# A change to a kernel

A Trainium2 kernel in Tile. Each change is traced through the code before it is run; then its result is given, and at the end why.

## The inputs

From the reference program:

~~~python
D_MODEL = 1024
BATCH = 1
SEQ = 256
DEPTH = 2
GRID_W = 64
CTX_LEN = 256
N_EVEN = (DEPTH + 1) // 2
N_ODD = DEPTH // 2
MLA_HEADS = 8
QK_NOPE_DIM = 64
QK_ROPE_DIM = 32
QK_HEAD_DIM = QK_NOPE_DIM + QK_ROPE_DIM
V_HEAD_DIM = 64
Q_LORA_RANK = 384
KV_LORA_RANK = 256
QK_SCALE = QK_HEAD_DIM ** -0.5
ROPE_BASE = 10000.0
BLOCK_Q = 128
CONV_GROUPS = 8
CONV_GROUP_DIM = 64
CONV_DIM = CONV_GROUPS * CONV_GROUP_DIM
CONV_WIDTH = 3
CONV_OFFSET = Q_LORA_RANK + KV_LORA_RANK + QK_ROPE_DIM
IN_PROJ_DIM = CONV_OFFSET + 3 * CONV_DIM
MIX_OUT_DIM = MLA_HEADS * V_HEAD_DIM + CONV_DIM
FOURIER_GROUPS = 4
FOURIER_GROUP_DIM = D_MODEL // FOURIER_GROUPS
D_FF = ((8 * D_MODEL + 3 * 256 - 1) // (3 * 256)) * 256
EPS = 1e-6
DEPTH_2 = 1
MIX_WIDTH = D_MODEL
HEAD_DIM = 64
ATTN_WIDTH = MIX_WIDTH // 2
N_Q_HEADS = ATTN_WIDTH // HEAD_DIM
N_KV_HEADS = 2
KV_GROUP = N_Q_HEADS // N_KV_HEADS
KV_WIDTH = N_KV_HEADS * HEAD_DIM
WINDOW = 128
ATTN_BLOCK = 128
LRU_BLOCKS = 8
LRU_C = 8.0
def setup_inputs(seed=0):
    out = dict(first_inputs(seed))
    for name, value in second_inputs(seed + 1).items():
        if name != "x":
            out[name + "_2"] = value
    return out
def setup_inputs(seed=0):
    import zlib
    import numpy as np
    out = dict(_drawn_inputs(seed))
    spreads = {}
    factors = {'ctx': 2.976,
     'norm2_g': 2.867,
     'q_norm_g': 8.0,
     'kv_norm_g': 8.0,
     'q_gain': 8.0,
     'k_gain': 8.0,
     'g_mix_2': 3.084,
     'conv_b_2': 16.395,
     'b_rg_a_2': 64.0,
     'b_rg_x_2': 63.091,
     'sinks_2': 64.0,
     'g_attn_out_2': 25.178,
     'g_lru_out_2': 26.847,
     'b_router_2': 44.168,
     'b_gu_2': 60.262,
     'b_down_2': 64.0,
     'b_ada_2': 2.77,
     'g_ffn_2': 8.0}
    for name, (base, spread) in spreads.items():
        noise = np.random.default_rng([zlib.crc32(name.encode()), seed]).standard_normal(out[name].shape)
        drawn = base * np.exp(spread * noise) if base else spread * noise
        out[name] = __import__('jax').numpy.asarray(drawn.astype(out[name].dtype))
    for name, factor in factors.items():
        out[name] = (out[name] * factor).astype(out[name].dtype)
    return out
~~~

## The kernel

This version passes the check below. Parts that the changes do not touch are left out, as marked.

~~~python
from contextlib import ExitStack
import concourse.bass as bass
import concourse.tile as tile
from concourse import mybir
from concourse.bass import ds
from concourse.masks import make_identity
from concourse._compat import with_exitstack
F32 = mybir.dt.float32
F32R = mybir.dt.float32r
BF16 = mybir.dt.bfloat16
I32 = mybir.dt.int32
AF = mybir.ActivationFunctionType
ALU = mybir.AluOpType
AX = mybir.AxisListType
PSUM = bass.MemoryType.PSUM
EPS = 1e-6
D = 1024
T = 256
NK = D // 128
NF = 22
NE = 32
CAPS = [128, 96, 128] + [96] * 5 + [64] * 10 + [32] * 14
BLOCKS = ([[0], [1, 31], [8, 9], [18, 19], [10, 11], [2]] + [[3 + j, 30 - j] for j in range(5)]
          + [[12 + 2 * j, 13 + 2 * j] for j in range(3)] + [[20 + 2 * j, 21 + 2 * j] for j in range(3)])
PIECES = [(0, 512), (512, 256), (768, 256)]
QSCALE = 96 ** -0.5
BIG = 3e38
C_U = 0
# ... lines 29 to 33 left out
C_ROUTE = 353
# ... lines 35 to 67 left out
def kernel_body(ctx: ExitStack, tc: tile.TileContext, I, cst_in, att_in, dft_in, out, dbg=None):
# ... lines 69 to 71 left out
    V = nc.vector
    mm = nc.tensor.matmul
    const = ctx.enter_context(tc.tile_pool(name="const", bufs=1))
# ... lines 75 to 82 left out
    ps_acc, ps_mm, ps_aux = Banks(0, 1, 2, 3), Banks(4, 5), Banks(6, 7)
    ident = const.tile([128, 128], F32, name="ident")
    make_identity(nc, ident)
    cst = const.tile([128, C_ROUTE], F32, name="cst")
# ... lines 87 to 90 left out
    class Ring:
# ... lines 92 to 103 left out
        def add(self, load, units=()):
# ... lines 105 to 128 left out
        def done(self, i):
            self.finished.add(i)
            self.fill()
        def ahead(self):
            while self.u_split < min(len(self.units), self.u_used + self.la, self.hold):
# ... lines 134 to 136 left out
                src = view(self.tiles[i])
# ... lines 138 to 177 left out
    def u_cols(n, c0, w=128, base=0):
# ... lines 179 to 200 left out
    def add_ffn(layer, between=None):
        w1, w3, w2 = I["ffn_w1"][layer], I["ffn_w3"][layer], I["ffn_w2"][layer]
        for f0 in range(0, NF, 4):
            n = min(4, NF - f0)
            c0 = f0 * 128
# ... lines 206 to 255 left out
    ring.add(spec_cols(w_in2, 0, 512), [u_q(i) for i in range(4)])
# ... lines 257 to 265 left out
    ring.add(spec_rows(w_out2, 4, 4), [u_rows(D, j) for j in range(4)])
    ring.add(load_wattn, [u_rows(D, j) for j in range(4)])
    w_gu, w_dn = I["w_gu_2"][0], I["w_down_2"][0]
    def expert(e, by_cols=False):
        gu = w_gu[ds(e, 1)].rearrange("o (q k p) n -> q p (o k) n", k=2, p=128)
# ... lines 271 to 304 left out
    mods = {k: const.tile([128, 48], F32, name=f"mod{k}") for k in (0, 1, 2, "c")}
# ... lines 306 to 308 left out
    pc = p1.enter_context(tc.tile_pool(name="pc", bufs=1))
    att = pc.tile([128, C_ATT], F32, name="att")
    vt0 = pc.tile([128, 128], F32, name="vt0")
    cT = pc.tile([128, NK, 32], F32, name="cT")
    c2T = pc.tile([128, NK, 32], F32, name="c2T")
    qkg = pc.tile([128, 2, 96], F32, name="qkg")
    gcol = pc.tile([96, 2], F32, name="gcol")
    sinkb = pc.tile([128, 8], F32, name="sinkb")
# ... lines 317 to 324 left out
        mm(ps, w[0], x[0], start=start, stop=False)
        mm(ps, w[0], x[1], start=False, stop=False)
        mm(ps, w[1], x[0], start=False, stop=stop)
    def by_k(unit, width=128, nk=NK):
        return [u[:, :nk * width].rearrange("p (k n) -> p k n", k=nk) for u in unit]
    def gemm(ps, unit, x, nk=NK, width=128):
# ... lines 331 to 333 left out
    def gemm3(pss, units, x):
        ws = [by_k(u) for u in units]
        for j, ks in ((0, (0, 1)), (1, (0, 1)), (0, (2, 3, 4)), (1, (2, 3, 4)), (2, (0, 1, 2, 3, 4)), (0, (5, 6, 7)), (1, (5, 6, 7)),
                      (2, (5, 6, 7))):
            for k in ks:
                mm3(pss[j], (ws[j][0][:, k], ws[j][1][:, k]), (x[0][:, k], x[1][:, k]), k == 0, k == NK - 1)
    class Stats:
        def __init__(self, bank, n, width):
            self.ps = bank("ssq")
            self.n, self.scale = n, float(width) ** -0.5
            self.sqs, self.i = [], 0
        def sq(self, src):
            t = wk.tile([128, T], F32, tag="sq", name="sq", bufs=4)
            act(t, src, AF.Square, scale=self.scale)
            self.sqs.append([t[:, 128 * a:128 * a + 128] for a in range(2)])
        def mm(self, most=NK):
            for _ in range(min(most, len(self.sqs) - self.i)):
                for a in range(2):
                    mm(self.ps[:, a:a + 1], self.sqs[self.i][a], ones[:, 0:1],
                       start=(self.i == a == 0), stop=(self.i == self.n - 1 and a == 1))
                self.i += 1
        def rsqrt(self):
            self.r = wk.tile([128, 2], F32, tag="r2", name="r2", bufs=2)
            act(self.r, self.ps[:, :2], AF.Sqrt, bias=eps)
            V.reciprocal(self.r, self.r)
        def spread(self):
            for a in range(2):
                mm(self.ps[:, 256 + 128 * a:384 + 128 * a], self.r[:, a:a + 1].to_broadcast([128, 128]), ident, start=True, stop=True)
            return self.ps[:, 256:]
    def stats(src, n, width, bank):
        st = Stats(bank, n, width)
        for k in range(n):
            st.sq(src(k))
# ... lines 367 to 371 left out
    def affine(g, mod, c0):
        A = wk.tile([128, NK], F32, tag="affA", name="affA", bufs=2)
        V.scalar_tensor_tensor(A, mod[:, c0 + 8:c0 + 16], 1.0, g, op0=ALU.add, op1=ALU.mult)
        return A, mod[:, c0:c0 + 8]
    def split(hi, lo, src):
        act(hi, src, AF.Identity)
        V.tensor_tensor(lo, src, hi.bitcast(F32), ALU.subtract)
    def modulate(src, rs, A, B, dst, between=None):
        fs = []
        for k in range(NK + 1):
            if between and k in between:
                between[k]()
            if k < NK:
                f = wk.tile([128, T], F32, tag="nt", name="nt", bufs=3)
                V.scalar_tensor_tensor(f, src[:, k], A[:, k:k + 1], rs, op0=ALU.mult, op1=ALU.mult)
                act(dst[0][:, k], f, AF.Identity, bias=B[:, k:k + 1])
# ... lines 388 to 391 left out
    def norm_in(st, step, A, B, dst, between=None):
# ... lines 393 to 401 left out
        modulate(xT, rs, A, B, dst, between)
    class Ada:
        def __init__(self, key, g, bank):
            self.key, self.g, self.bank = key, g, bank
            self.stat = c2T if key == 2 else cT
            bias = (vt0[:, 0:48], vt0[:, 48:96], vt1[:, 0:48])[key]
            self.outs = [(0, mods[key], bias)] + ([(1, mods["c"], bias)] if (key, g) == (0, 0) else [])
        def step(self, q):
            rid = ada_specs[self.key, self.g][q]
            assert rid < ring.loaded
# ... lines 412 to 414 left out
            for kk in range(2):
                k = 2 * q + kk
                for c in range(4):
                    mm(self.ps[32 * c:32 * c + 32, :], self.stat[:, k], raw[:, kk, 512 * c:512 * c + 512],
                       start=(k == 0), stop=(k == NK - 1))
            ring.done(rid)
        def evac(self):
            self.ev = wk.tile([128, 512], F32, tag="adaev", name="adaev", bufs=1)
            act(self.ev, self.ps, AF.Identity)
        def finish(self, bank=None):
# ... lines 425 to 428 left out
            for j in range(4):
                nc.tensor.transpose(pt[:, 128 * j:128 * j + 128], self.ev[:, 128 * j:128 * j + 128], ident)
            pv = pt.rearrange("p (j q c) -> p q j c", j=4, q=4)
            for c, mod, bias in self.outs:
                V.tensor_tensor(mod[:, 16 * g:16 * g + 16].rearrange("p (q j) -> p q j", q=4), pv[:, :, :, c],
                                bias[:, 16 * g:16 * g + 16].rearrange("p (q j) -> p q j", q=4), ALU.add)
    mr = ExitStack()
    mxr = mr.enter_context(tc.tile_pool(name="mxr", bufs=1, side="right"))
# ... lines 437 to 440 left out
    xt = t8([128, 2, D], F32, "xt")
    nc.sync.dma_start(xt, I["x"][0].rearrange("(a p) d -> p a d", p=128))
    vc = mx.tile([24, 128], F32, tag="qs", bufs=2, name="vc")
    for j, nm in enumerate(("c", "c_ctx", "c_2")):
        a = I[nm]
# ... lines 446 to 448 left out
    ct = t8([128, 2, D], F32, "ct")
    v0 = mx.tile([128, 128], F32, tag="qs", bufs=2, name="v0")
    nc.gpsimd.dma_start(v0[0:96, :], I["ada_b"].rearrange("l (a b) -> (l a) b", b=128))
    nc.gpsimd.dma_start(v0[96:112, :], I["norm1_g"].rearrange("l (a b) -> (l a) b", b=128))
    nc.gpsimd.dma_start(v0[112:128, :], I["norm2_g"].rearrange("l (a b) -> (l a) b", b=128))
# ... lines 454 to 458 left out
    nc.gpsimd.dma_start(v1[r0:r0 + 4, :].rearrange("p (h b) -> p h b", h=2),
                        I["g_attn_out_2"][0].rearrange("(h a b) -> a h b", h=2, b=64))
    NV1 = r0 + 4
    def row(ap, n):
        return bass.AP(tensor=ap.tensor, offset=ap.offset, ap=[[0, 128], [1, n]])
    nc.gpsimd.dma_start(qkg[:, 0], row(I["q_gain"], 96))
    nc.gpsimd.dma_start(qkg[:, 1], row(I["k_gain"], 96))
    nc.gpsimd.dma_start(sinkb, row(I["sinks_2"], 8))
    V.memset(gcol, 1.0)
    for j, nm in enumerate(("q_gain", "k_gain")):
        nc.gpsimd.dma_start(gcol[0:64, j:j + 1], I[nm][0, 0:64].rearrange("(a b) -> a b", b=1))
    V.memset(cT, 0.0)
    V.memset(c2T, 0.0)
    pv = ps_aux("pvc")
    nc.tensor.transpose(pv[:, :24], vc, ident[:24, :24])
    pvr = pv[:, :24].rearrange("p (j k) -> p k j", j=3)
    act(cT[:, :, 0:2], pvr[:, :, 0:2], AF.Silu)
    act(c2T[:, :, 0:1], pvr[:, :, 2:3], AF.Identity)
    def vcol(key, n):
        return vt1[:, VT1[key]:VT1[key] + n]
    def to_feature(src, dst):
        pb = Banks(6, 7)
        for j in range(4):
            ps = pb("tr")
            for k2 in range(2):
                for a in range(2):
                    nc.tensor.transpose(ps[:, 256 * k2 + 128 * a:256 * k2 + 128 * a + 128],
                                        src[:, a, (2 * j + k2) * 128:(2 * j + k2 + 1) * 128], ident)
# ... lines 487 to 489 left out
    st = stats(lambda k: xT[:, k], NK, D, Banks(4))
    for q in range(3):
        ada.step(q)
        if q == 0:
            rs = st.spread()
            nc.sync.dma_start(ct, I["ctx"][0].rearrange("(a p) d -> p a d", p=128))
    pv = Banks(6)("pv0")
    nc.tensor.transpose(pv[:, :128], v0, ident)
# ... lines 498 to 502 left out
    A, B = affine(vt0[:, 96:104], mods[0], 0)
# ... lines 504 to 519 left out
    st = stats(lambda k: cxT[:, k], NK, D, Banks(7))
    pv = Banks(6)("pv1")
    nc.tensor.transpose(pv[:, :NV1], v1[:NV1, :], ident[:NV1, :NV1])
    V.tensor_copy(vt1[:, :NV1], pv[:, :NV1])
    A, B = affine(vt0[:, 96:104], mods["c"], 0)
    ring.la = 2
    ring.ahead()
    for j in range(3):
        act(sqq[:, j], pss[j], AF.Square, scale=384 ** -0.5)
# ... lines 529 to 535 left out
    def conv_c(j):
        ps = pg("cvc")
        gemm(ps[:, :T], ring.take(), h)
        act(cc[:, j], ps[:, :T], AF.Identity)
# ... lines 540 to 542 left out
    for j in range(2):
        u = ring.take()
        ps = pg("ckv")
        gemm(ps[:, :T], u, h)
        gemm(ps[:, T:], u, hc)
        act(sqk[:, j], ps, AF.Square, scale=256 ** -0.5)
        act(ckg[:, j], ps, AF.Identity, scale=vcol("kvng", 2)[:, j:j + 1])
    u = ring.take()
    ps = pg("kpe")
    gemm(ps[:32, :T], u, h, width=32)
    gemm(ps[:32, T:], u, hc, width=32)
    act(kpT, ps[:32], AF.Identity)
    sT = (mxr.tile([128, 4, T], F32R, name="sThi"), mxr.tile([128, 4, T], F32R, name="sTlo"))
    aT = (mxr.tile([128, 4, T], F32R, name="aThi"), mxr.tile([128, 4, T], F32R, name="aTlo"))
    def conv_u(j):
        ps = pg("cvu")
        gemm(ps[:, :T], ring.take(), h)
        def rest():
            zz = mx.tile([128, T + 2], F32, tag="zz", bufs=2, name="zz")
            V.memset(zz[:, 0:1], 0.0)
            V.memset(zz[:, T + 1:T + 2], 0.0)
            V.tensor_tensor(zz[:, 1:T + 1], ps[:, :T], cc[:, j], ALU.mult)
            cw = vcol("cw", 12).rearrange("p (w a) -> p w a", w=3)
            V.tensor_scalar(cc[:, j], zz[:, 0:T], cw[:, 0, j:j + 1], None, op0=ALU.mult)
            for w in (1, 2):
                V.scalar_tensor_tensor(cc[:, j], zz[:, w:w + T], cw[:, w, j:j + 1], cc[:, j], op0=ALU.mult, op1=ALU.add)
        later.append(rest)
    def conv_b(j):
        ps = pg("cvb")
        gemm(ps[:, :T], ring.take(), h)
        def rest():
            V.tensor_tensor(cc[:, j], ps[:, :T], cc[:, j], ALU.mult)
            split(sT[0][:, j], sT[1][:, j], cc[:, j])
        later.append(rest)
# ... lines 577 to 579 left out
    ps = ps_aux("ssq6")
# ... lines 581 to 586 left out
    act(r6, ps[:, :6], AF.Sqrt, bias=eps)
    V.reciprocal(r6, r6)
    kpe = mx.tile([128, 4, 32], F32, name="kpe")
    ps = ps_aux("kpet")
    for a in range(4):
        nc.tensor.transpose(ps[:, 32 * a:32 * a + 32], kpT[:, 128 * a:128 * a + 128], ident[:32, :32])
# ... lines 593 to 595 left out
    def rope(dst, src, a, nh):
        s = src.rearrange("p h (r x d) -> p h r x d", r=2, x=2)
        d = dst.rearrange("p h (r x d) -> p h r x d", r=2, x=2)
        c = cs(C_COS, a)[:, None].to_broadcast([128, nh, 2, 8])
        sn = cs(C_SIN, a)[:, None].to_broadcast([128, nh, 2, 8])
# ... lines 601 to 613 left out
    def heads_to_T(src, dst, gc, a):
        for hh in range(2):
            ps = ps_aux("hT")
            for j in range(4):
                nc.tensor.transpose(ps[:96, 128 * j:128 * j + 128], src[:, 4 * hh + j], ident)
            d = dst[0][:, 4 * hh:4 * hh + 4] if len(dst) == 1 else dst[hh]
            act(d[:, :, 128 * a:128 * a + 128], ps[:96].rearrange("p (j t) -> p j t", j=4), AF.Identity, scale=gc)
    raw_uq = ring.tiles[r_uq][:, :2304].rearrange("p (k n) -> p k n", k=3)
    raw_ukv = ring.tiles[r_ukv][:, :2048].rearrange("p (k n) -> p k n", k=2)
    def q_part(a):
        qs = mx.tile([128, 8, 96], F32, tag="qs", name="qs", bufs=2)
        for hh in range(2):
# ... lines 626 to 629 left out
            act(qs[:, 4 * hh:4 * hh + 4], ps[:, :384].rearrange("p (j d) -> p j d", j=4), AF.Identity,
                scale=r6[:, a:a + 1])
# ... lines 632 to 634 left out
        V.tensor_reduce(ms, tmp, axis=AX.X, op=ALU.add)
        act(ms, ms, AF.Sqrt, bias=eps, scale=1.0 / 96)
        V.reciprocal(ms, ms)
        V.tensor_tensor(qs, qs, ms[:, :, None].to_broadcast([128, 8, 96]), ALU.mult)
        V.tensor_tensor(tmp[:, :, 64:96], qs[:, :, 64:96], qkg[:, 0, 64:96][:, None].to_broadcast([128, 8, 32]), ALU.mult)
        rope(qs[:, :, 64:96], tmp[:, :, 64:96], a, 8)
        return lambda: heads_to_T(qs, qT, gcol[:, 0:1], a)
    def k_part(a):
        kn = mx.tile([128, 8, 64], F32, tag="kn", bufs=1, name="kn")
        for hh in range(2):
# ... lines 645 to 649 left out
            act(kn[:, 4 * hh:4 * hh + 4], pr[:, :, 0:64], AF.Identity, scale=r6[:, 2 + a:3 + a])
            act(vv[:, a, 4 * hh:4 * hh + 4], pr[:, :, 64:128], AF.Identity, scale=r6[:, 2 + a:3 + a])
# ... lines 652 to 658 left out
        V.tensor_scalar(ms, ms, sp1, None, op0=ALU.add)
        act(ms, ms, AF.Sqrt, bias=eps, scale=1.0 / 96)
        V.reciprocal(ms, ms)
        V.tensor_tensor(kf[:, :, 0:64], kn, ms[:, :, None].to_broadcast([128, 8, 64]), ALU.mult)
# ... lines 663 to 669 left out
        V.tensor_tensor(kf[:, :, 64:96], kr.to_broadcast([128, 8, 32]), ms[:, :, None].to_broadcast([128, 8, 32]), ALU.mult)
# ... lines 671 to 674 left out
    ring.done(r_uq)
# ... lines 676 to 688 left out
    ring.done(r_ukv)
# ... lines 690 to 715 left out
    def soft_exp(i):
        if i < len(steps):
# ... lines 718 to 722 left out
            act(p, ps, AF.Exp, bias=m1[:, 0:1], scale=QSCALE, accum_out=m1[:, 1:2])
# ... lines 724 to 728 left out
    for i, (hd, a) in enumerate(steps):
# ... lines 730 to 739 left out
        pp = ps_aux("pT")
        for j in range(4):
            nc.tensor.transpose(pp[:, 128 * j:128 * j + 128], p[:, 128 * j:128 * j + 128], ident)
        act(pT[hd][:, :, 128 * a:128 * a + 128], pp.rearrange("p (j t) -> p j t", j=4), AF.Identity)
        if a == 1 and hd % 2 == 1:
# ... lines 745 to 749 left out
            def rest(pav=pav, n=hd // 2):
                act(aT[0][:, n], pav[:, :T], AF.Identity)
                V.tensor_tensor(aT[1][:, n], pav[:, :T], aT[0][:, n].bitcast(F32), ALU.subtract)
            later.append(rest)
# ... lines 754 to 762 left out
    def out_proj(xa, xb, gate, st):
        pr = Banks(4, 5)
        order = [4, 5, 6, 7, 0, 1, 2, 3]
        for n in range(NK):
# ... lines 767 to 769 left out
            for i, k in enumerate(order):
# ... lines 771 to 775 left out
    st = Stats(Banks(7), NK, D)
    out_proj(aT, sT, mods[0][:, 16:24], st)
# ... lines 778 to 785 left out
    rq = ctx.enter_context(tc.tile_pool(name="rq", bufs=1, side="right"))
    bias = rq.tile([96, 3 * D], BF16, name="bias")
# ... lines 788 to 792 left out
    def ffn(mod, gain, st, gap, mid=None, extra=()):
# ... lines 794 to 797 left out
        accs = [ps_acc(f"w2_{j}") for j in range(4)]
        pr = Banks(4, 5)
        nst = Stats(Banks(7), NK, D)
# ... lines 801 to 814 left out
        for f in range(NF):
            if f == 0:
                u1, u3 = ring.take(2)
                p1_, p3_ = pr("h1")[:, :T], pr("h3")[:, :T]
                ws = [by_k(u) for u in (u1, u3)]
                for k in range(NK + 4):
                    for j, ps in enumerate((p1_, p3_)):
                        i = k - 4 * j
                        if 0 <= i < NK:
                            mm3(ps, (ws[j][0][:, i], ws[j][1][:, i]), (h[0][:, i], h[1][:, i]), i == 0, i == NK - 1)
# ... lines 825 to 852 left out
    st = ffn(mods[0], vt0[:, 112:120], st, Ada(1, 0, Banks(6)), Ada(1, 2, Banks(6)))
# ... lines 854 to 857 left out
    A, B = affine(vt0[:, 104:112], mods[1], 0)
    norm_in(st, gap.step, A, B, h)
    s3 = ExitStack()
    yp = s3.enter_context(tc.tile_pool(name="yp", bufs=1))
# ... lines 862 to 865 left out
    def dft_features(g):
        Y = (yp.tile([128, 2, 512], F32R, tag="Yhi", name="Yhi", bufs=2), yp.tile([128, 2, 512], F32R, tag="Ylo", name="Ylo", bufs=2))
        for a in range(2):
            ps = p_y("y1")
            for k in range(2):
                sl = slice(128 * a, 128 * a + 128)
                mm3(ps, (h[0][:, 2 * g + k, sl], h[1][:, 2 * g + k, sl]), (tw[0][:, k], tw[1][:, k]), k == 0, k == 1)
            for s, sg in ((0, 1.0), (1, -1.0)):
                sl = slice(256 * s, 256 * s + 256)
                act(Y[0][:, a, sl], ps[:, sl], AF.Identity, scale=sg)
                V.scalar_tensor_tensor(Y[1][:, a, sl], ps[:, sl], sg, Y[0][:, a, sl].bitcast(F32), op0=ALU.mult, op1=ALU.subtract)
        Ys[g] = Y
    def dft_tokens(g):
        Y = Ys.pop(g)
        for lh in range(2):
            ps = p_z("y2")[:, :T]
            n = 0
            for a in range(2):
                for s in range(2):
                    c0 = 256 * s + 128 * lh
                    mm3(ps, (Y[0][:, a, c0:c0 + 128], Y[1][:, a, c0:c0 + 128]),
                        (tw[0][:, a, 256 * s:256 * s + 256], tw[1][:, a, 256 * s:256 * s + 256]), n == 0, n == 3)
                    n += 1
            act(ff[0][:, 2 * g + lh], ps, AF.Identity)
# ... lines 890 to 898 left out
    st = Stats(Banks(7), NK, D)
    for n in range(NK):
        ps = p_y("wf")[:, :T]
# ... lines 902 to 904 left out
        V.scalar_tensor_tensor(xT[:, n], ps, mods[1][:, 16 + n:17 + n], xT[:, n], op0=ALU.mult, op1=ALU.add)
# ... lines 906 to 913 left out
    def load_bias(i):
        t = bp.tile([96, 512], F32, tag="braw", name="braw", bufs=2)
        src = I["b_gu_2"][0][:, 512 * i:512 * i + 512] if i < 4 else I["b_down_2"][0][:, 512 * (i - 4):512 * (i - 4) + 512]
        for j in range(3):
            nc.gpsimd.dma_start(t[32 * j:32 * j + 32], src)
# ... lines 919 to 921 left out
    nc.gpsimd.dma_start(wr, I["w_router_2"][0].rearrange("(k p) e -> p k e", p=128))
    nc.gpsimd.dma_start(brow, row(I["b_router_2"], NE))
    nc.gpsimd.dma_start(cst, cst_in)
    def split_bias(i, step):
        c = slice(512 * i, 512 * i + 512)
        if step == 0:
            V.tensor_copy(bias[:, c], braw[i])
        else:
            for j in ((1, 2), (2,))[step - 1]:
                sl = slice(32 * j, 32 * j + 32)
                V.tensor_tensor(braw[i][sl], braw[i][sl], bias[sl, c], ALU.subtract)
                V.tensor_copy(bias[sl, c], braw[i][sl])
# ... lines 934 to 955 left out
    st = ffn(mods[1], vt0[:, 120:128], st, Ada(2, 0, Banks(6)),
# ... lines 957 to 963 left out
    A, B = affine(vcol("g_mix", 8), mods[2], 0)
# ... lines 965 to 972 left out
    for j, nm in enumerate(("w_rg_a_2", "w_rg_x_2")):
        V.memset(wg[j], 0.0)
        for e in range(2):
            nc.gpsimd.dma_start(wg[j][64 * e:64 * e + 64, :, 64 * e:64 * e + 64],
                                I[nm][0].rearrange("(a e) i j -> e i a j", e=2)[e])
# ... lines 978 to 982 left out
    def conv2(j, ps):
        act(xc[:, j], ps, AF.Identity, bias=vcol("cb2", 4)[:, j:j + 1], scale=cw2[:, 3, j:j + 1])
# ... lines 985 to 988 left out
    def product(name, ps=None):
# ... lines 990 to 1000 left out
    for i in range(4):
        conv2(i, pss[i])
        act(q2[:, i], product("q2"), AF.Identity)
    def gates(j):
        ps = b4("gate")
        for e in range(2):
            mm(ps[:, T * e:T * e + T], wg[e][:, j], xc[:, j], start=True, stop=True)
        act(gr[:, j], ps[:, :T], AF.Sigmoid, bias=vcol("ba", 4)[:, j:j + 1])
        act(gi[:, j], ps[:, T:], AF.Sigmoid, bias=vcol("bx", 4)[:, j:j + 1])
    b4 = Banks(0, 1, 2, 6)
    for j in range(4):
        gates(j)
    for j in range(4):
        act(th[:, j], gr[:, j], AF.Tanh, scale=ls[:, 5, j:j + 1])
    kz = m2.tile([128, 2, T], F32, name="kz")
    V.memset(kz, 0.0)
    ps = product("k2")
    act(kz[0:64, 0], ps[0:64], AF.Identity)
    act(kz[64:128, 1], ps[64:128], AF.Identity)
    ps = product("v2")
    vT = m2.tile([128, T], F32, name="vT")
    act(vT, ps, AF.Identity)
    v2 = m2.tile([128, 2, 128], F32, name="v2")
    ps = ps_aux("v2t")
    for a in range(2):
        nc.tensor.transpose(ps[:, 128 * a:128 * a + 128], vT[:, 128 * a:128 * a + 128], ident)
# ... lines 1027 to 1029 left out
    V.tensor_copy(identb, ident)
# ... lines 1031 to 1036 left out
    def scores2(g):
        for b in range(2):
            ps = psp.tile([128, 512], F32, tag=f"b{P_S[g][b]}", name="sc2")
            sc2[g, b] = ps
            if g == 0:
                mm(ps, identb, maskb[:, 1:2].to_broadcast([128, 4, 128]), start=True, stop=False)
                for i in range(2):
                    mm(ps[:, T * i:T * i + T], q2[:, 2 * b + i, 0:128], kz[:, :, 0:128], start=False, stop=(i == 1))
            else:
                mm(ps, identb, maskb[:, None].to_broadcast([128, 2, 2, 128]), start=True, stop=False)
                mm(ps, q2[:, 2 * (g - 1) + b, 128:256], kz, start=False, stop=True)
    def soft2(g):
# ... lines 1049 to 1058 left out
        for c in range(nh):
            act(p[:, c], sc2[g, c // m][:, L * (c % m):L * (c % m) + L], AF.Exp, bias=sm[:, 1, c:c + 1], scale=0.125,
# ... lines 1061 to 1063 left out
    def norm2(g):
# ... lines 1065 to 1068 left out
        for b in range(2):
            sl = slice(nh // 2 * b, nh // 2 * b + nh // 2)
            V.tensor_tensor(p[:, sl], p[:, sl], sm[:, 3, sl][:, :, None].to_broadcast([128, nh // 2, L]), ALU.mult)
    def trans2(g):
        pf = p2[g].rearrange("p h l -> p (h l)")
        t = m2.tile([128, 8, 128], F32, tag=("pT0", "pT1", "q2")[g], name="pT2")
        for b in range(2):
            ps = b6("pT2")
            for j in range(4):
                nc.tensor.transpose(ps[:, 128 * j:128 * j + 128], pf[:, 128 * (4 * b + j):128 * (4 * b + j) + 128], ident)
            act(t[:, 4 * b:4 * b + 4], ps.rearrange("p (j t) -> p j t", j=4), AF.Identity)
# ... lines 1080 to 1089 left out
    for j in range(4):
        act(gr[:, j], gr[:, j], AF.Exp, scale=ls[:, 4, j:j + 1])
    pxg = []
    def gate_x(b):
        ps = pg("xg")
        for j in range(2):
            product("xg", ps[:, T * j:T * j + T])
# ... lines 1097 to 1103 left out
    V.scalar_tensor_tensor(th, u2, 1.0, th, op0=ALU.add, op1=ALU.mult)
    V.tensor_scalar(th, th, 0.0, None, op0=ALU.max)
# ... lines 1106 to 1124 left out
    act(sq_l, lru, AF.Square, scale=512 ** -0.5)
# ... lines 1126 to 1135 left out
    for c in range(2):
        act(sqa[:, c], O[c].rearrange("p (i t) -> p i t", i=4), AF.Square, scale=512 ** -0.5)
# ... lines 1138 to 1154 left out
    for k in range(5):
        if k < 4:
            f = wk.tile([128, T], F32, tag="nt", name="nt", bufs=3)
            V.scalar_tensor_tensor(f, lru[:, k], vcol("glru", 4)[:, k:k + 1], rs_l, op0=ALU.mult, op1=ALU.mult)
            act(mg[0][:, 4 + k], f, AF.Identity)
# ... lines 1160 to 1164 left out
    for c in range(2):
        sl = slice(128 * c, 128 * c + 128)
        f = m2.tile([128, 4, 128], F32, tag=f"pT{c}", name="af")
        V.tensor_tensor(f, O[c].rearrange("p (i t) -> p i t", i=4), vcol("gattn", 4)[:, :, None].to_broadcast([128, 4, 128]), ALU.mult)
        V.tensor_tensor(f, f, rs_a[:, None, sl].to_broadcast([128, 4, 128]), ALU.mult)
        split(mg[0][:, 0:4, sl], mg[1][:, 0:4, sl], f)
    s4.close()
    mq = ctx.enter_context(tc.tile_pool(name="mq", bufs=1, side="right"))
    ring.add_slots(mq, 3, "m")
    ring.fill()
    gt = mods[2][:, 16:24]
# ... lines 1176 to 1178 left out
    for k in (4, 5, 6, 7, 0, 1, 2, 3):
# ... lines 1180 to 1184 left out
        if k == 6:
            ab = rq.tile([128, 2, NK], F32, name="ab")
            A, B = affine(vcol("g_ffn", 8), mods[2], 24)
# ... lines 1188 to 1191 left out
            V.tensor_tensor(wra, wr, A[:, :, None].to_broadcast([128, NK, NE]), ALU.mult)
        if k == 7:
            ps = pg("rb")
            for j in range(NK):
                mm(ps[:, :NE], B[:, j:j + 1].to_broadcast([128, 128]), wr[:, j], start=(j == 0), stop=(j == NK - 1))
            V.tensor_tensor(brow, brow, ps[:, :NE], ALU.add)
    if dbg == "mix2":
        for n in range(NK):
            V.scalar_tensor_tensor(xT[:, n], half(n), gt[:, n:n + 1], xT[:, n], op0=ALU.mult, op1=ALU.add)
    if finish("mix2"):
        return
    p1.close()
    mc = ctx.enter_context(tc.tile_pool(name="mc", bufs=1, side="right"))
    mn = ctx.enter_context(tc.tile_pool(name="mn", bufs=1))
    ring.add_slots(mn, 3, "n")
    ring.fill()
    iota = cst[:, C_IOTA:C_IOTA + 128]
    esel = cst[:, C_SEL:C_SEL + NE]
    xtok = mc.tile([128, 2, D], F32, name="xtok")
    oh0 = mc.tile([96, 128], BF16, name="oh0")
    V.tensor_copy(oh0, esel[0:96, 0:1].to_broadcast([96, 128]))
    mask = mc.tile([128, 2, NE], BF16, name="mask")
    s6 = ExitStack()
    rt = s6.enter_context(tc.tile_pool(name="rt", bufs=1))
# ... lines 1216 to 1221 stand in the diff
    p_t = [[psp.tile([128, 512], F32, tag=f"b{(0, 1, 4, 5)[2 * j + a]}", name="xt") for j in range(2)] for a in range(2)]
    p_lg = []
    def turned(n):
        for a in range(2):
            nc.tensor.transpose(p_t[a][n // 4][:, 128 * (n % 4):128 * (n % 4) + 128], xT[:, n, 128 * a:128 * a + 128], ident)
    def logits(n):
        for a in range(2):
            mm(p_lg[a][:, :NE], xT[:, n, 128 * a:128 * a + 128], wra[:, n], start=(n == 0), stop=(n == NK - 1))
    for n in range(NK):
        V.scalar_tensor_tensor(xT[:, n], half(n), gt[:, n:n + 1], xT[:, n], op0=ALU.mult, op1=ALU.add)
        if n == 3:
            p_lg += [psp.tile([128, 512], F32, tag=f"b{2 + a}", name="lgp") for a in range(2)]
        turned(n)
        if n == 3:
            for a in range(2):
                act(junk, p_t[a][0], AF.Square, scale=float(D) ** -0.5, accum_out=ssp[:, a, 0:1])
        if n == 6:
            logits(0)
    for a in range(2):
        act(junk, p_t[a][1], AF.Square, scale=float(D) ** -0.5, accum_out=ssp[:, a, 1:2])
# ... lines 1242 to 1246 left out
    act(rtok, rtok, AF.Sqrt, bias=eps)
    V.reciprocal(rtok, rtok)
    for a in range(2):
        act(xtok[:, a, 512:], p_t[a][1], AF.Identity)
# ... lines 1251 to 1254 left out
    def start_gu(oh, n, cs=range(4)):
        gu = []
        for c in cs:
            gu.append(ps_acc(f"gu{c}"))
            mm(gu[-1][:n], oh[:, :n], bias[:, 512 * c:512 * c + 512], start=True, stop=False)
        return gu
    gu = start_gu(oh0, CAPS[0], (0, 1))
# ... lines 1262 to 1276 left out
    for a in range(2):
        act(ex[:, a], lg[:, a], AF.Exp, bias=mx0[:, a, 0:1])
    ps = pr("pos")
# ... lines 1280 to 1282 left out
    p_cnt = ps_mm("cnt")
    for a in range(2):
        mm(p_cnt[:, :NE], onesb, mask[:, a], start=(a == 0), stop=(a == 1))
    gu += start_gu(oh0, CAPS[0], (2, 3))
    def gates_all():
# ... lines 1288 to 1290 left out
        V.tensor_tensor(gateu, gateu, mx0[:, :, 1:2].to_broadcast([128, 2, NE]), ALU.mult)
# ... lines 1292 to 1299 left out
    def rank():
        V.tensor_copy(cnts, p_cnt[:, :NE])
        V.scalar_tensor_tensor(rk[:, 1], cnts, 64.0, cst[:, C_KEY:C_KEY + NE], op0=ALU.mult, op1=ALU.add)
# ... lines 1303 to 1307 left out
    def expert_ids():
        ps = ps_mm("ex")
        mm(ps[0:1, 0:NE], cst[0:NE, C_EV:C_EV + 1], P[0:NE], start=True, stop=True)
        V.tensor_copy(exi, ps[0:1, 0:NE])
        V.tensor_copy(exf, ps[0:1, 0:NE])
    def overflow():
        ps = ps_mm("nr")
        mm(ps[:, :NE], ones[0:NE], rk[0:NE, 0], start=True, stop=True)
        V.tensor_tensor(rk[:, 1], ps[:, :NE], cst[:, C_CAP:C_CAP + NE], ALU.subtract)
# ... lines 1317 to 1322 left out
    def turn():
        ps = ps_mm("pgT")
        for j in range(2):
            for a in range(2):
                nc.tensor.transpose(ps[0:NE, 256 * j + 128 * a:256 * j + 128 * a + 128], pg2[:, j, a], ident)
        t = new_gy()[0:NE, 0:512]
        V.tensor_copy(t, ps[0:NE])
        pgT.append(t)
    def by_rank():
        ps = ps_mm("pgP")
# ... lines 1333 to 1340 left out
    mp = ctx.enter_context(tc.tile_pool(name="mp", bufs=1))
    acc = const.tile([128, 2, D], F32, tag="x", name="acc")
    order = []
    for b in BLOCKS:
        offs = [sum(CAPS[r] for r in b[:j]) for j in range(len(b))]
        order.append([(r, slice(o, o + CAPS[r])) for r, o in zip(b, offs)])
    assert sorted(r for b in BLOCKS for r in b) == list(range(NE))
    LAST = len(order) - 1
    def add_block(b):
        ls = [expert(nc.sync.value_load(exi[0:1, r:r + 1], min_val=0, max_val=NE - 1), b is order[LAST]) for r, _ in b if r > 1]
        ids = [[ring.add(l[q]) for l in ls] for q in range(6)]
        if b[0][0] == 1:
            return [[i] + l for i, l in zip(moe_raw[1], ids)]
        return ids
    raws = {0: [[i] for i in moe_raw[0]]}
    def onehots(name, parts, pos, scale):
        t = mp.tile([128, 2, 128], F32, tag=name, name=name, bufs=1)
        for j, sl in enumerate(parts):
            for a in range(2):
                V.tensor_scalar(t[:, a, sl], iota[:, :sl.stop - sl.start], pos[j][a], scale[j][a], op0=ALU.is_equal, op1=ALU.mult)
        return t
    def onehot(parts, cols):
        oh = mp.tile([96, 128], BF16, tag="oh", name="oh", bufs=2)
        for sl, c in zip(parts, cols):
            V.tensor_copy(oh[:, sl], c.to_broadcast([96, sl.stop - sl.start]))
        return oh
    def gather(S, n, j):
        ps = ps_aux("xg")
        for k in range(4):
            f = 4 * j + k
            for a in range(2):
                mm(ps[:, 128 * k:128 * k + n], xtok[:, a, 128 * f:128 * f + 128], S[:, a, :n], start=(a == 0), stop=(a == 1))
        return ps
    def modulated(ps, n, j, xg):
        for k in range(4):
            f = 4 * j + k
            act(xg[:, f, :n], ps[:, 128 * k:128 * k + n], AF.Identity, bias=B[:, f:f + 1], scale=A[:, f:f + 1])
    def new_xg():
        return mp.tile([128, NK, 128], F32, tag="xg", name="xg", bufs=1)
    def back(W, n):
        ps = ps_aux("WT")
        for a in range(2):
            nc.tensor.transpose(ps[:n, 128 * a:128 * a + 128], W[:, a, :n], ident)
# ... lines 1384 to 1398 stand in the diff
    def new_gy():
        return mp.tile([128, D], F32, tag="gy", name="gy", bufs=1)
    def new_aT():
        return mp.tile([128, NK, 128], F32, tag="aT", name="aT", bufs=1)
    def expert_act(gu, n, aT):
        gy = new_gy()
        g = [gy[:n, 512 * c:512 * c + 512] for c in range(2)]
        s = [aT[:n, 4 * c:4 * c + 4].rearrange("p k s -> p (k s)") for c in range(2)]
        for c in range(2):
            V.tensor_scalar(g[c], gu[c][:n], 7.0, None, op0=ALU.min)
            act(s[c], g[c], AF.Sigmoid, scale=1.702)
        for c in range(2):
            V.tensor_tensor(g[c], g[c], s[c], ALU.mult)
            V.tensor_scalar(s[c], gu[2 + c][:n], 7.0, -7.0, op0=ALU.min, op1=ALU.max)
            V.scalar_tensor_tensor(g[c], s[c], 1.0, g[c], op0=ALU.add, op1=ALU.mult)
        return gy
    def act_T(g, n, c, aT):
        ps = ps_aux("aT")
        for k in range(4):
            nc.tensor.transpose(ps[:, 128 * k:128 * k + n], g[:n, 512 * c + 128 * k:512 * c + 128 * k + 128], ident[:n, :n])
        act(aT[:, 4 * c:4 * c + 4, :n], ps.rearrange("p (k s) -> p k s", k=4)[:, :, :n], AF.Identity)
    def start_y(oh, n):
        ys = [ps_mm(f"y{c}") for c in range(2)]
        for c in range(2):
            mm(ys[c][:n], oh[:, :n], bias[:, 2 * D + 512 * c:2 * D + 512 * c + 512], start=True, stop=False)
        return ys
    def down(ys, aT, weights, parts, q, between=None):
        ws = [w.rearrange("p (k n) -> p k n", k=4) for w in weights(4 + q)]
        for kk in range(4):
            k = 4 * q + kk
            if kk == 2 and between:
                between()
            for c in range(2):
# ... lines 1432 to 1441 stand in the diff
                else:
                    V.tensor_tensor(acc[:, a, sl], acc[:, a, sl], ps, ALU.add)
    def block_weights(i):
        def weights(q, done=False):
            if done:
                for r in raws[i][q]:
                    ring.done(r)
                return None
            return [ring.tiles[r] for r in raws[i][q]]
        return weights
# ... lines 1452 to 1462 stand in the diff
    def queue(n):
        nonlocal nq
        while nq < min(n, len(order)):
            raws[nq] = add_block(order[nq])
            nq += 1
        ring.fill()
    class Final:
# ... lines 1470 to 1482 stand in the diff
        def start(self):
            self.r = mp.tile([128, 2, 4], F32, tag="fin", name="fin", bufs=1)
            self.sq = mp.tile([128, 512], F32, tag="xg", name="sq", bufs=1)
        def piece(self, j, sl):
            for a in range(2):
                act(self.sq[:, :sl.stop - sl.start], acc[:, a, sl], AF.Square, scale=float(D) ** -0.5, accum_out=self.r[:, a, j:j + 1])
                if j == 0:
                    V.tensor_tensor(self.o[:, a, sl], acc[:, a, sl], self.gf[:, sl], ALU.mult)
        def write(self):
            r = self.r[:, :, 3]
            V.tensor_reduce(r, self.r[:, :, 0:3], axis=AX.X, op=ALU.add)
            act(r, r, AF.Sqrt, bias=eps)
            V.reciprocal(r, r)
            for a in range(2):
                act(self.o[:, a, :512], self.o[:, a, :512], AF.Identity, scale=r[:, a:a + 1])
                V.scalar_tensor_tensor(self.o[:, a, 512:], acc[:, a, 512:], r[:, a:a + 1], self.gf[:, 512:], op0=ALU.mult, op1=ALU.mult)
                nc.sync.dma_start(out[0].rearrange("(a p) d -> p a d", p=128)[:, a], self.o[:, a])
    def overflow_items():
# ... lines 1501 to 1503 left out
        with tc.For_i(0, trips, 1):
# ... lines 1505 to 1507 left out
            V.scalar_tensor_tensor(ot[:, 1], ov[:, 0], cnt, ot[:, 0], op0=ALU.is_gt, op1=ALU.mult)
            def pick(src, col, n=128):
                V.scalar_tensor_tensor(ot[:n, 0], src, 1.0, ot[:n, 1], op0=ALU.mult, op1=ALU.mult, accum_out=o1[:n, col:col + 1])
                return o1[:, col:col + 1]
            first = pick(ov[:, 1], 1)
            cap = pick(cst[:, C_CAP:C_CAP + NE], 2)
            V.tensor_tensor(o1[:, 3:4], cnt, first, ALU.subtract)
            V.scalar_tensor_tensor(o1[:, 3:4], o1[:, 3:4], 128.0, cap, op0=ALU.mult, op1=ALU.add)
            pos = [pick(posm[:, a], 4 + a) for a in range(2)]
            V.tensor_scalar(o1[:, 4:6], o1[:, 4:6], o1[:, 3:4], None, op0=ALU.subtract)
            gts = [pick(gateP[:, a], 6 + a) for a in range(2)]
            ecol = pick(P, 8)
            pick(exf, 9, 1)
            ei = mp.tile([1, 1], I32, tag="ei", name="ei", bufs=1)
            V.tensor_copy(ei, o1[0:1, 9:10])
            parts = [slice(0, 128)]
            S, W = onehots("S", parts, [pos], [rts]), onehots("W", parts, [pos], [gts])
# ... lines 1525 to 1535 stand in the diff
            WT = back(W, 128)
            gu = start_gu(oh, 128)
            gate_up(gu, xg, weights, parts)
            g = expert_act(gu, 128, aT)
            for c in range(2):
                act_T(g, 128, c, aT)
            ys = start_y(oh, 128)
            for q in range(2):
                down(ys, aT, weights, parts, q)
            y = new_gy()
            for c in range(2):
                V.tensor_tensor(y[:, 512 * c:512 * c + 512], ys[c], final.gt[:, 512 * c:512 * c + 512], ALU.mult)
            combine(y, WT, 128)
            final.start()
            for j, (c0, w) in enumerate(PIECES):
                final.piece(j, slice(c0, c0 + w))
            final.write()
            V.tensor_scalar(cnt, cnt, 1.0, None, op0=ALU.add)
    parts = [sl for _, sl in order[0]]
    n = extent(parts)
    S = maps(0, "S")
    xg = new_xg()
    for j in range(2):
        modulated(gather(S, n, j), n, j, xg)
    rank()
    gates_all()
    oh, WT, prev = oh0, None, []
    def gates():
# ... lines 1564 to 1579 stand in the diff
        aT = new_aT()
        g = expert_act(gu, n, aT)
        ps = gather(S, m, 0)
        act_T(g, n, 0, aT)
        modulated(ps, m, 0, xg)
        ys = start_y(oh, n)
# ... lines 1586 to 1624 stand in the diff
_INS = ['x', 'c', 'ctx', 'c_ctx', 'ada_w', 'ada_b', 'norm1_g', 'norm2_g', 'w_in', 'q_norm_g', 'kv_norm_g', 'w_uq',
        'w_ukv', 'q_gain', 'k_gain', 'conv_w', 'w_o', 'w_fourier', 'ffn_w1', 'ffn_w3', 'ffn_w2', 'c_2', 'w_ada_2',
        'b_ada_2', 'g_mix_2', 'w_in_2', 'conv_w_2', 'conv_b_2', 'w_rg_a_2', 'b_rg_a_2', 'w_rg_x_2', 'b_rg_x_2',
        'lru_lambda_2', 'sinks_2', 'g_attn_out_2', 'g_lru_out_2', 'w_out_2', 'g_ffn_2', 'w_router_2', 'b_router_2',
        'w_gu_2', 'b_gu_2', 'w_down_2', 'b_down_2', 'g_final_2']
_OUTS = [((1, 256, 1024), 'float32')]
def kernel(**inputs):
    import numpy as _np
    import concourse.bacc as _bacc
    import concourse.tile as _tile
    from concourse import mybir as _mybir
    from concourse.bass_utils import run_bass_kernel_spmd as _run
    nc = _bacc.Bacc("TRN2", target_bir_lowering=False, num_devices=1)
    arrays, args = {}, {}
    for name in _INS:
        a = _np.ascontiguousarray(inputs[name])
        arrays[f"in_{name}_dram"] = a
        args[name] = nc.dram_tensor(f"in_{name}_dram", a.shape, _mybir.dt.from_np(a.dtype), kind="ExternalInput").ap()
    consts = []
    for name, a in zip(("cst", "att", "dft"), _constants()):
# ... lines 1645 to 1652 left out
~~~

## The check

Each version is built for the chip and then run in the instruction-level simulator with its race detector on. The run must end, and the outputs must be finite and agree with the reference within bounds. A version can fail by a data race, a semaphore race, a deadlock, NaN or inf, wrong values, a read of memory that it has not written, or a refusal by the build. The simulator fills memory that was never written with NaN and refuses most reads of bytes that still belong to an earlier tile. Tile gives a tile its slot at its first write; tiles of one tag take their slots in the order in which the code first writes them, while other ready work may be reordered; a deadlock over slots is found when the kernel is built.

## Change 1, to the kernel above

~~~diff
--- before.py
+++ after.py
@@ -1216,6 +1216,8 @@
     ub = rt.tile([128, 2, 128], BF16, name="ub")
     V.tensor_copy(ub[:, 0], cst[:, C_U:C_U + 128])
     V.memset(ub[:, 1], 1.0)
+    g_fin = cst[0:NK, C_U:C_U + 128]
+    nc.gpsimd.dma_start(g_fin, I["g_final_2"].rearrange("(k p) -> k p", p=128))
     umat, onesb = ub[:, 0], ub[:, 1]
     ssp = rt.tile([128, 2, 2], F32, name="ssp")
     junk = rt.tile([128, 512], F32, name="junk")
@@ -1384,15 +1386,19 @@
         WT = mp.tile([128, T], F32, tag="WT", name="WT", bufs=2)
         act(WT[:n], ps[:n, :T], AF.Identity)
         return WT
-    def gate_up(gu, xg, weights, parts, between=()):
+    def narrow(gu, c, sl):
+        return gu[c][sl]
+    def wide(gu, c, sl):
+        return gu[c // 2][64 * (c % 2) + sl.start:64 * (c % 2) + sl.stop]
+    def gate_up(gu, xg, weights, parts, between=(), place=narrow):
         between = list(between)
         for q in range(4):
             ws = [w.rearrange("p (k n) -> p k n", k=2) for w in weights(q)]
             for kk in range(2):
                 k = 2 * q + kk
                 for c in range(4):
-                    for j, sl in enumerate(parts):
-                        mm(gu[c][sl], xg[:, k, sl], ws[j][:, kk, 512 * c:512 * c + 512], start=False, stop=(k == NK - 1))
+                    for e, sl in enumerate(parts):
+                        mm(place(gu, c, sl), xg[:, k, sl], ws[e][:, kk, 512 * c:512 * c + 512], start=False, stop=(k == NK - 1))
             weights(q, True)
             if between:
                 between.pop(0)()
@@ -1432,10 +1438,11 @@
                 for j, sl in enumerate(parts):
                     mm(ys[c][sl], aT[:, k, sl], ws[j][:, kk, 512 * c:512 * c + 512], start=False, stop=(k == NK - 1))
         weights(4 + q, True)
-    def combine(y, WT, n, first=False, sls=(slice(0, 512), slice(512, 1024))):
-        for sl in sls:
+    def combine(y, WT, n, first=False):
+        for c in range(2):
             for a in range(2):
-                ps = ps_aux("cb")[:, :sl.stop - sl.start]
+                ps = ps_aux("cb")
+                sl = slice(512 * c, 512 * c + 512)
                 mm(ps, WT[:n, 128 * a:128 * a + 128], y[:n, sl], start=True, stop=True)
                 if first:
                     V.tensor_copy(acc[:, a, sl], ps)
@@ -1452,11 +1459,12 @@
     def extent(parts):
         return parts[-1].stop
     rts = [rtok[:, a:a + 1] for a in range(2)]
-    def maps(i, name):
+    def maps(i, name, times=1):
         parts = [sl for _, sl in order[i]]
         src = [(r, (posu, gateu) if r < 2 else (posm, gateP)) for r, _ in order[i]]
         pos = [[z[0][:, a, r:r + 1] for a in range(2)] for r, z in src]
-        return onehots(name, parts, pos, [rts if name == "S" else [z[1][:, a, r:r + 1] for a in range(2)] for r, z in src])
+        parts = [slice(sl.start + 64 * j, sl.stop + 64 * j) for j in range(times) for sl in parts]
+        return onehots(name, parts, pos * times, times * [rts if name == "S" else [z[1][:, a, r:r + 1] for a in range(2)] for r, z in src])
     def bias_map(i):
         return onehot([sl for _, sl in order[i]], [(esel if r < 2 else P)[0:96, r:r + 1] for r, _ in order[i]])
     nq = 1
@@ -1470,13 +1478,16 @@
         def __init__(self, t):
             self.o = t[:, :2 * D].rearrange("p (a d) -> p a d", a=2)
             self.gt, self.gf = t[:, 2 * D:3 * D], t[:, 3 * D:]
-            nc.gpsimd.dma_start(self.gf, row(I["g_final_2"], D))
             for c in range(2):
+                sl = slice(512 * c, 512 * c + 512)
                 ps = ps_aux("gt")
+                pf = ps_aux("gf")
                 for k in range(4):
-                    col = 40 + 4 * c + k
-                    mm(ps[:, 128 * k:128 * k + 128], mods[2][:, col:col + 1].to_broadcast([128, 128]), ident, start=True, stop=True)
-                act(self.gt[:, 512 * c:512 * c + 512], ps, AF.Identity)
+                    d = 4 * c + k
+                    mm(ps[:, 128 * k:128 * k + 128], mods[2][:, 40 + d:41 + d].to_broadcast([128, 128]), ident, start=True, stop=True)
+                    mm(pf[:, 128 * k:128 * k + 128], ident[0:NK, d:d + 1].to_broadcast([NK, 128]), g_fin, start=True, stop=True)
+                act(self.gt[:, sl], ps, AF.Identity)
+                act(self.gf[:, sl], pf, AF.Identity)
             for a in range(2):
                 V.tensor_tensor(acc[:, a], acc[:, a], self.gt, ALU.mult)
                 V.tensor_tensor(acc[:, a], acc[:, a], xtok[:, a], ALU.add)
@@ -1525,11 +1536,10 @@
             oh = onehot(parts, [ecol[0:96]])
             loads = expert(nc.sync.value_load(ei[0:1, 0:1], min_val=0, max_val=NE - 1))
             def weights(q, done=False):
-                if done:
-                    return None
-                t = mq.tile([128, 4096], F32, tag=f"m{q % 3}", name=f"ow{q}", bufs=1)
-                loads[q](t)
-                return [t]
+                if not done:
+                    t = mq.tile([128, 4096], F32, tag=f"m{q % 3}", name=f"ow{q}", bufs=1)
+                    loads[q](t)
+                    return [t]
             xg, aT = new_xg(), new_aT()
             for j in range(2):
                 modulated(gather(S, 128, j), 128, j, xg)
@@ -1564,16 +1574,16 @@
         nonlocal WT
         WT = back(maps(0, "W"), n)
         ids()
-    def rest(S, W, n):
+    def rest(S, W, n, n_w):
         nonlocal WT
         modulated(gather(S, n, 1), n, 1, xg)
-        WT = back(W, n)
+        WT = back(W, n_w)
     def add_prev():
         combine(*prev.pop())
     for i, b in enumerate(order[:LAST]):
-        gate_up(gu, xg, block_weights(i), parts, [lambda: rest(S, W, n), add_prev] if i == 1 else [add_prev] if i else [gates, turn, by_rank])
+        gate_up(gu, xg, block_weights(i), parts, [lambda: rest(S, W, n, n), add_prev] if i == 1 else [add_prev] if i else [gates, turn, by_rank])
         queue(i + 4)
-        S, W, oh_n = maps(i + 1, "S"), maps(i + 1, "W"), bias_map(i + 1)
+        S, W, oh_n = maps(i + 1, "S"), maps(i + 1, "W", 2 if i + 1 == LAST else 1), bias_map(i + 1)
         parts_n = [sl for _, sl in order[i + 1]]
         m = extent(parts_n)
         xg = new_xg()
@@ -1586,39 +1596,63 @@
         down(ys, aT, block_weights(i), parts, 0, lambda: act_T(g, n, 1, aT))
         prev.append((WT, n, i == 0))
         if i:
-            rest(S, W, m)
+            rest(S, W, m, 128 if i + 1 == LAST else m)
         down(ys, aT, block_weights(i), parts, 1)
         y = new_gy()
         for c in range(2):
             act(y[:n, 512 * c:512 * c + 512], ys[c][:n], AF.Identity)
         prev[0] = (y, *prev[0])
         parts, n, oh = parts_n, m, oh_n
-        gu = start_gu(oh, n)
+        if i < LAST - 1:
+            gu = start_gu(oh, n)
+    assert parts == [slice(0, 32), slice(32, 64)]
+    def start_wide(c0, w):
+        ps = ps_acc("wide")[:, :w]
+        for h in range(2):
+            mm(ps[64 * h:64 * h + 64], oh[:, :64], bias[:, c0 + w * h:c0 + w * h + w], start=True, stop=False)
+        return ps
+    gu = [start_wide(D * c, 512) for c in range(2)]
     wts = block_weights(LAST)
     fins = []
     def new_final():
         slot = next(z for z in ring.slots if z[2] in raws[LAST][0] + raws[LAST][1] and z[1][0] != "m")
         fins.append(Final(slot[0].tile([128, 4096], F32, tag=slot[1], name="of", bufs=1)))
-    gate_up(gu, xg, wts, parts, [add_prev, new_final])
+    gate_up(gu, xg, wts, parts, [add_prev, new_final], wide)
     final = fins[0]
     aT = new_aT()
-    g = expert_act(gu, n, aT)
+    y = new_gy()
+    g, s = y[:, :512], aT[:, 4:8].rearrange("p k s -> p (k s)")
+    V.tensor_scalar(g, gu[0], 7.0, None, op0=ALU.min)
+    act(s, g, AF.Sigmoid, scale=1.702)
     act(mc.tile([128, 1], F32, name="warm2"), eps, AF.Sqrt)
-    for c in range(2):
-        act_T(g, n, c, aT)
+    V.tensor_scalar(y[:, 512:], gu[1], 7.0, -7.0, op0=ALU.min, op1=ALU.max)
+    V.scalar_tensor_tensor(g, y[:, 512:], 1.0, g, op0=ALU.add, op1=ALU.mult)
+    V.tensor_tensor(g, g, s, ALU.mult)
+    act_T(g, 128, 0, aT)
     final.start()
     y = new_gy()
-    for j, (c0, w) in enumerate(PIECES):
-        sl = slice(c0, c0 + w)
-        ps = ps_acc("yp")[:, :w]
-        mm(ps[:n], oh[:, :n], bias[:, 2 * D + c0:2 * D + c0 + w], start=True, stop=False)
-        o = (0, 0, NK * PIECES[1][1])[j]
-        for t, p in zip(wts(4 + min(j, 1)), parts):
-            t = t[:, o:o + NK * w].rearrange("p (k n) -> p k n", k=NK)
-            for k in range(NK):
-                mm(ps[p], aT[:, k, p], t[:, k], start=False, stop=(k == NK - 1))
-        V.tensor_tensor(y[:n, sl], ps[:n], final.gt[:n, sl], ALU.mult)
-        combine(y, WT, n, sls=[sl])
+    for j, (c0, w2) in enumerate(PIECES):
+        w = w2 // 2
+        ps = start_wide(2 * D + c0, w)
+        o = NK * (c0 - PIECES[min(j, 1)][0])
+        ws = [t[:, o:o + NK * w2].rearrange("p (k n) -> p k n", k=NK) for t in wts(4 + min(j, 1))]
+        for k in range(NK):
+            for h in range(2):
+                for p, t in zip(parts, ws):
+                    mm(ps[64 * h + p.start:64 * h + p.stop], aT[:, k % 4, 64 * (k // 4) + p.start:64 * (k // 4) + p.stop],
+                       t[:, k, w * h:w * h + w], start=False, stop=(k == NK - 1))
+        for h in range(2):
+            p = slice(64 * h, 64 * h + 64)
+            V.tensor_tensor(y[p, c0:c0 + w], ps[p], final.gt[p, c0 + w * h:c0 + w * h + w], ALU.mult)
+        sl = slice(c0, c0 + w2)
+        for a in range(2):
+            pc = [(ps_aux, ps_mm)[a]("cb")[:, :w] for h in range(2)]
+            for h in range(2):
+                p = slice(64 * h, 64 * h + 64)
+                mm(pc[h], WT[p, 128 * a:128 * a + 128], y[p, c0:c0 + w], start=True, stop=True)
+            for h in range(2):
+                z = acc[:, a, c0 + w * h:c0 + w * h + w]
+                V.tensor_tensor(z, z, pc[h], ALU.add)
         final.piece(j, sl)
     final.write()
     overflow_items()
~~~

### Trace

1. Hunks in order.
- H1: `g_fin = cst[0:NK, C_U:C_U + 128]`, filled by a GpSimd DMA from `g_final_2` as [8,128].
- H2: `gate_up` gains `place`; `wide` maps chunk c to bank `gu[c // 2]`, partitions 64·(c%2) + sl.
- H3: `combine` loses `sls` and always does two 512-column halves.
- H4: `maps` gains `times`, repeating the parts at +64 columns.
- H5: `Final` builds `gf` by matmul into a second `ps_aux` tile instead of a DMA.
- H6: overflow `weights` reworded, same behaviour.
- H7: `rest` gains `n_w`; W for the last block is doubled; WT is 128 rows.
- H8: no `start_gu` for the last block; `start_wide`; new activation code; new down projection and combine in halves through `ps_acc`, `ps_aux`, `ps_mm`.

2. H1, overwrite of `cst`. With `C_U = 0` the DMA writes partitions 0..7, columns 0..127. The earlier reader `V.tensor_copy(ub[:, 0], cst[:, C_U:C_U + 128])` is traced before it, so Tile makes the DMA wait. The later printed readers use `C_IOTA`, `C_SEL`, `C_KEY`, `C_EV` and `C_CAP`; their offsets stand in lines left out. No printed later line reads `C_U`. Both sides are fp32, so there is no cast.

3. H5. `ident[0:NK, d:d + 1].to_broadcast([NK, 128])` is lhsT [8,128] with row d all ones. The output is `g_fin[d, n]` on every partition, which is `g_final[128d + n]`, placed at column 512c + 128k + n with d = 4c + k. That is the right column. Both operands start at partition 0. Each matmul has start and stop, so clearing the bank's bits leaves earlier columns' data in place. For c = 0, `gt` and `gf` take the two `ps_aux` banks; for c = 1 each waits on the c = 0 `act`, which needs no c = 1 matmul. No cycle forms. Both halves of `gf` are written before `final.piece`.

4. The last block. BLOCKS ends with j = 2: [24, 25]. CAPS indices 18..31 are 32, so parts are 0:32 and 32:64, as asserted.

5. `start_wide(D * c, 512)`. For c = 0: h = 0 writes partitions 0:64 from bias 0:512, h = 1 writes 64:128 from 512:1024. For c = 1: 1024:1536 and 1536:2048. `wide(gu, c, sl)` sends chunk 1 to `gu[0]` at 64 + sl and chunk 2 to `gu[1]` at sl, which matches those bias columns. Does the h = 1 start clear the group of h = 0? The Trainium skill, PSUM — Partial Sum Buffer, gives the cleared region as the bank times the quadrants written; h = 0 covers quadrants 0-1, h = 1 quadrants 2-3. The later 32-row matmuls at 0, 32, 64, 96 find their bits set and add. The bias matmul has K = 96 and the others K = 128, all from row 0, the pairing `start_gu` and `gate_up` already form; no second row tile enters the bank.

6. `ps_acc` slots. Trip LAST−1 skips `start_gu`; the two `wide` tiles and three piece tiles follow in rotation over banks 0-3. `gu[0]` and `gu[1]` are last read by the two `tensor_scalar` lines, before the fifth tile needs a reused bank. The third piece's bank is therefore free.

7. Activation. `g = y[:, :512]` holds min(gate, 7) on all 128 partitions: features 0:512 on partitions 0:64, 512:1024 on 64:128. `gu[1]` has the same layout for the linear half. The result is (clip + 1)·g·sigmoid(1.702 g), with s taken before g is overwritten, since `act(s, g, ...)` is traced first. All SBUF inputs start at partition 0. `s` lives in `aT[:, 4:8]`; `act_T(g, 128, 0, aT)` writes `aT[:, 0:4, :128]`, which is disjoint.

8. Layout of `aT`. Transpose k of `g[:, 128k:128k+128]` gives column p = token slot p%64, feature 512·(p//64) + 128k + f. For global chunk k the code reads `aT[:, k % 4, 64 * (k // 4) + p]`: k = 0 gives feature 0.., k = 5 gives 512 + 128 = 640 = 128·5, k = 7 gives 896. These agree.

9. Weights offset. j = 0: o = 0, w2 = 512, tile `wts(4)`, 4096 columns. j = 1: o = 8·(512 − 512) = 0. j = 2: o = 8·(768 − 512) = 2048, ending at 4096. The old code had (0, 0, 8·256); the values are equal. `t[:, k, w*h:w*h+w]` covers output columns c0 + wh onward, matching bias `2D + c0 + w*h` and `final.gt[p, c0 + w * h:...]`. Widths are 256, 128, 128.

10. `V.tensor_tensor(y[p, c0:c0 + w], ps[p], final.gt[p, ...])`: one PSUM input, one SBUF input at the same start partition. `gt` is written on all 128 partitions. `y` columns 0:256, 512:640, 768:896 are each written on both halves before the matmul reads them. The second `new_gy()` (bufs=1) waits for the four transposes that read `g`, and those need nothing from the new `y`.

11. W and WT. With times = 2 the parts are 0:32, 32:64, 64:96, 96:128, and `pos * times` gives ranks 24, 25, 24, 25 in the same order. All 128 columns are written, so `back(W, 128)` reads nothing unwritten, and WT rows 64:128 repeat rows 0:64. LAST−1 > 0, so `rest(S, W, m, 128)` runs; `prev.append` takes the old WT before it. The i = 1 lambda passes n for both. WT has bufs=2: the pending WT and the new one.

12. Combine in halves. `mm(pc[h], WT[p, ...], y[p, ...])` uses row tile 0 for h = 0 and row tile 64 for h = 1. The same PSUM page warns that different row tiles must not write one bank at once. `pc` is built from two calls of one `Banks`, giving banks 6 and 7 for a = 0 and 4 and 5 for a = 1, each a separate live tile. The body of `Banks` is left out; `start_y` holds two `ps_mm` tiles live together, which needs alternating tags. The adds cover acc columns c0..c0+w2: 0:512, 512:768, 768:1024, each once per a, before `final.piece(j, sl)`.

13. H3. The remaining calls, `add_prev` and the overflow `combine(y, WT, 128)`, used the default slices, which the new loop reproduces. The overflow loop still uses `final.gt`, `final.gf` and narrow placement. In `rest` of the last trip and in `act_T`, each `ps_aux` tile is drained by its own `act` before the bank is reused.

14. Weighing. No new SBUF tile appears. Indices, PSUM bits and slot order close in steps 5 to 12. The riskiest new accesses are the two row-tile matmuls, closed by `pc = [(ps_aux, ps_mm)[a]("cb")[:, :w] for h in range(2)]`, and the DMA into `cst`, ordered after the `ub` copy. Omitted lines leave some doubt about another reader of `C_U`. The version should pass.

Verdict before the run: it passes the check (chance of passing: 77 in 100).

### Result

The version passed the check.

## Why change 1 passed

A near version failed with a data race:

~~~text
PsumBankConflict: PSUM bank conflict (core 0): PE WRITE(cb_12227) and the earlier PE WRITE(cb_12227) both use PSUM bank 0, partitions 0-31, and nothing orders them: the earlier instruction is PE instruction #7802 and engine PE is only synchronized with PE instructions through #7801. PSUM collision: two Tensor Engine matmuls from different row tiles (stationary operands at SBUF partitions 0 and 64, tiling mode 64x128) write the same PSUM bank quadrant (partitions 0-127 and 0-127) without ordering. The PE array runs different row tiles of one tiling mode concurrently; on trn2 this is NRT error 1004 (PSUM_COLLISION) at 4 or more fp32 columns per matmul and silently wrong sums at 1-2 columns.
[cut]
~~~

From that version to this one:

~~~diff
--- before.py
+++ after.py
@@ -1647,9 +1647,11 @@
         sl = slice(c0, c0 + w2)
         for a in range(2):
-            pc = ps_aux("cb")[:, :w2]
+            pc = [(ps_aux, ps_mm)[a]("cb")[:, :w] for h in range(2)]
             for h in range(2):
                 p = slice(64 * h, 64 * h + 64)
-                mm(pc[:, w * h:w * h + w], WT[p, 128 * a:128 * a + 128], y[p, c0:c0 + w], start=True, stop=True)
-            V.tensor_tensor(acc[:, a, sl], acc[:, a, sl], pc, ALU.add)
+                mm(pc[h], WT[p, 128 * a:128 * a + 128], y[p, c0:c0 + w], start=True, stop=True)
+            for h in range(2):
+                z = acc[:, a, c0 + w * h:c0 + w * h + w]
+                V.tensor_tensor(z, z, pc[h], ALU.add)
         final.piece(j, sl)
     final.write()
~~~

The riskiest new code is the combine of the last block. `mm(pc[h], WT[p, ...], y[p, ...])` takes its stationary operand from SBUF partition 0 for h = 0 and partition 64 for h = 1, and both write all 128 PSUM partitions. These are two row tiles.

The rule comes from the Trainium skill, PSUM — Partial Sum Buffer: TensorE writes from different row tiles of one tiling mode into one bank and quadrant must be ordered by software, or they collide. The message states the same rule.

The line `pc = [(ps_aux, ps_mm)[a]("cb")[:, :w] for h in range(2)]` gives each h its own tile, from `Banks(6, 7)` for a = 0 and `Banks(4, 5)` for a = 1.

The near version used one tile, `pc = ps_aux("cb")[:, :w2]`, and wrote `pc[:, w * h:w * h + w]`: disjoint columns of one bank. The message names `cb_12227` for both writes, stationary operands at partitions 0 and 64, and PE instruction #7802 as unordered. It gives error 1004 at 4 or more fp32 columns; w is 256, 128, 128. The function `combine` was never exposed, since `WT[:n]` always starts at partition 0. The passing version's behaviour on a chip: not run.

The trace in hindsight. The forecast was right. Step 12 decided it: it named row tiles 0 and 64, the rule, and the line that builds `pc`. Step 12 rested on the left-out body of `Banks`; the pass settles, in the simulator, that the two row tiles no longer write one bank without ordering. The numbers 6, 7 and 4, 5 come from the `Banks` arguments; the message reports "PSUM bank 0" for a `ps_aux` tile, so they are not confirmed as physical banks. Step 2 rested on left-out offsets of `cst`; the pass shows the overwrite of `C_U` spoils no result. Steps 3, 6 and 13 also assumed the rotation inside `Banks`.

To carry over. When a change splits a matmul's contraction rows into slices that start at different SBUF partitions, check that each row tile of one tiling mode writes its own PSUM tile, or that a wait or an explicit drain orders the writes; disjoint columns of one bank do not keep the writes apart.
